# A change to a kernel

A Trainium2 kernel in Tile. Each change is traced through the code before it is run; then its result is given, and at the end why.

## The inputs

From the reference program:

~~~python
D_MODEL = 1024
BATCH = 1
SEQ = 1024
DEPTH = 1
DEC_BATCH = 8
DEC_SEQ = 1
PAST_LEN = 256
PAGE_SIZE = 128
N_HEADS = 16
HEAD_DIM = 64
KV_HEADS = 4
Q_PER_KV = N_HEADS // KV_HEADS
ATTN_SCALE = HEAD_DIM ** -0.5
IDX_HEADS = 8
IDX_DIM = 64
IDX_SCALE = IDX_DIM ** -0.5
IDX_W_SCALE = IDX_HEADS ** -0.5
TOPK_MAX = 256
QBLK = 128
D_SGU = D_MODEL
SGU_GROUPS = 8
SGU_CH = D_SGU // SGU_GROUPS
CHUNK = 128
D_FF = 4 * D_MODEL
PLE_DIM = 256
EPS = 1e-6
IN_SPLITS = (N_HEADS * HEAD_DIM, KV_HEADS * HEAD_DIM, KV_HEADS * HEAD_DIM,
             IDX_HEADS * IDX_DIM, IDX_DIM, IDX_HEADS, D_SGU, D_SGU, D_MODEL, D_MODEL)
IN_WIDTH = sum(IN_SPLITS)
kernel_name = "dsa_gmlp_gated_hybrid_step"
_first_inputs = setup_inputs
_narrow_inputs = setup_inputs
~~~

The reference program's inputs, by name, type and shape:

~~~text
x_prompt: float32 [1, 1024, 1024]
x_sample: float32 [8, 1, 1024]
cache_k: float32 [1, 20, 128, 4, 64]
cache_v: float32 [1, 20, 128, 4, 64]
cache_kidx: float32 [1, 20, 128, 64]
page_table: int32 [8, 2]
p_prompt: float32 [1, 1, 1024, 256]
p_sample: float32 [1, 8, 1, 256]
g_mix: float32 [1, 1024]
w_in: float32 [1, 1024, 6216]
g_q: float32 [1, 64]
g_k: float32 [1, 64]
g_sgu: float32 [1, 1024]
w_s: float32 [1, 8, 128, 128]
b_s: float32 [1, 8, 128]
w_o: float32 [1, 1024, 1024]
g_ffn: float32 [1, 1024]
w_up: float32 [1, 1024, 4096]
w_down: float32 [1, 4096, 1024]
g_ple: float32 [1, 1024]
w_pg: float32 [1, 1024, 1024]
w_p: float32 [1, 256, 1024]
~~~

## The kernel

This version passes the check below. Parts that the changes do not touch are left out, as marked.

~~~python
from contextlib import ExitStack
import concourse.bass as bass
import concourse.tile as tile
from concourse import mybir
from concourse._compat import with_exitstack
from concourse.masks import make_identity
F32 = mybir.dt.float32
F32R = mybir.dt.float32r
I32 = mybir.dt.int32
AF = mybir.ActivationFunctionType
ALU = mybir.AluOpType
PSUM = bass.MemoryType.PSUM
DRAM = bass.MemoryType.DRAM
P = 128
D = 1024
S = 1024
NB = 8
T = S + NB
G = T // 3
KC = D // P
NT = S // P
HQ = 16
HKV = 4
HD = 64
HI = 8
PAST = 256
NPG = 2
LD = PAST + 1
TOPK = 256
TOPK_D = 64
FFB = 8
TH = T // 2
TQ = T // 4
DOWN = [FFB - 1] + list(range(FFB - 1))
EPS = 1e-6
NG, FILL = 2, 3.0
LAT, LAT2, SLACK, S_FIRST, T_LAST = 180.0, 60.0, 0.0, 1.5, 0.1
NSLOT = 37
AHEAD = {"q": -800.0, "k": -800.0, "v": -800.0, "ga": -800.0, "vb": -800.0, "u": -1500.0}
GROUP_NS = 3530.0
TAKEN = -3.2e38
FUTURE = -3.0e38
BETWEEN = -3.1e38
HIDE = -1e30
GROUPS = [(0, G), (G, 2 * G), (2 * G, 3 * G)]
LATE = [(TOPK, TOPK + (T - TOPK) // 2), (TOPK + (T - TOPK) // 2, T)]
class Counted:
    def __init__(self, eng, count):
        self._eng, self._count = eng, count
    def __getattr__(self, name):
        fn = getattr(self._eng, name)
        def call(*args, **kw):
            self._count(name, args, kw)
            return fn(*args, **kw)
        return call
@with_exitstack
def step_kernel(ctx, tc, xT, pT, w_in, w_o, w_up, w_down, w_pg, w_p, gv, gqk, wsT, b_s,
                cache_k, cache_v, cache_ki, pages, yT, kT, kiT, v_nat, vn_nat, vnsT):
    nc = tc.nc
    act, pool, sp = nc.scalar, nc.gpsimd, nc.sync
    clock = {"pe": 0.0, "dve": 0.0, "pump": False}
    def columns(ap):
        n = 1
        for d in ap.shape[1:]:
            n *= d
        return n
    def count_pe(name, args, kw):
        if name == "transpose":
            clock["pe"] += 108.0
        else:
            n = columns(args[2])
            clock["pe"] += n / 2.4 + 3.0 if args[2].dtype == F32R else max(n / 0.6, 215.0)
    def count_dve(name, args, kw):
        out = kw.get("in_values") if name == "match_replace" else kw.get("in_") if name == "max" else None
        if out is None:
            out = kw["out"] if "out" in kw else args[0]
        if not clock["pump"]:
            clock["dve"] = max(clock["dve"], clock["pe"])
        clock["dve"] += 1.05 * columns(out) + 70.0
    pe, dve = Counted(nc.tensor, count_pe), Counted(nc.vector, count_dve)
    cst = ctx.enter_context(tc.tile_pool(name="cst", bufs=1))
    big = ctx.enter_context(tc.tile_pool(name="slots", bufs=1))
    sml = ctx.enter_context(tc.tile_pool(name="small", bufs=1))
    ps = ctx.enter_context(tc.tile_pool(name="ps", bufs=1, space=PSUM))
    drm = ctx.enter_context(tc.tile_pool(name="drm", bufs=1, space=DRAM))
    ctx.enter_context(tc.manual_schedule())
    def slot(name, shape=(P, T), dt=F32):
        return big.tile(list(shape), dt, name=name, tag="s", bufs=NSLOT)
    def part(name):
        return big.tile([P, G], F32, name=name, tag="part", bufs=3)
    def wide(name, dt=F32):
        return big.tile([P, KC, T], dt, name=name, tag="wide", bufs=1)
    def small(name, shape, dt=F32, bufs=1):
        return sml.tile(list(shape), dt, name=name, tag=name, bufs=bufs)
    def bank(name):
        return ps.tile([P, 512], F32, name=name, tag="mm", bufs=4)
    def bank2(name):
        return ps.tile([P, 1024], F32, name=name, tag="big", bufs=2)
# ... lines 99 to 101 left out
    def later(n, fn):
        deferred.append([n, fn])
    def pump(ahead):
        clock["pump"] = True
        while background and clock["dve"] < clock["pe"] + GROUP_NS + ahead:
            try:
                if next(background[0]) is None:
                    break
            except StopIteration:
                background.pop(0)
        clock["pump"] = False
    paced = []
    tiny = []
    def drip():
        if tiny:
            tiny.pop(0)()
    def tick(ahead=None):
        for gen in list(paced):
            if next(gen, None) is None:
                paced.remove(gen)
        due = []
# ... lines 123 to 126 left out
        for d in due:
            deferred.remove(d)
            d[1]()
        while tiny:
            drip()
        if ahead is not None:
            pump(ahead)
    def flush():
        while deferred or tiny:
            while tiny:
                drip()
            tick()
    plan = [(w_in[c], KC, pool if c > 1 else dve) for c in range(w_in.shape[0])]
    plan += [(w_o[c], KC, dve) for c in range(KC)]
    plan += [(w_up[4 * f + c], KC, dve) for f in range(FFB) for c in (0, 2, 1, 3)]
    at_pg = len(plan)
    plan += [(w_pg[c], KC, dve) for c in range(KC)]
    pauses = (w_in.shape[0], at_pg)
    raws, halves = {}, {}
    at = [0]
    def load_weight(n):
        if n < len(plan) and n not in raws:
            src, k, _ = plan[n]
            raws[n] = slot("wraw", [P, k, P])
            sp.dma_start(out=raws[n], in_=src)
    def split_weight(n):
        if n < len(plan) and n not in halves:
            load_weight(n)
            _, k, eng = plan[n]
            hi = slot("whi", [P, k, P], F32R)
            lo = slot("wlo", [P, k, P], F32R)
            act.copy(hi, raws[n])
            eng.tensor_tensor(out=lo, in0=raws[n], in1=hi.bitcast(F32), op=ALU.subtract)
            halves[n] = (hi, lo)
    def weight():
        n = at[0]
        at[0] += 1
        split_weight(n)
        if n + 1 not in pauses:
            split_weight(n + 1)
            if n + 2 not in pauses:
                load_weight(n + 2)
        return halves.pop(n)
    def dense(A, groups=GROUPS, W=None, base=0):
        hi, lo = W or weight()
        n = len(A[0])
        for a, b in groups:
            p = bank("acc")
            for k in range(n):
                for w, x in ((hi, A[0]), (hi, A[1]), (lo, A[0])):
                    mm(p[:, :b - a], w[:, base + k, :], x[k][:, a:b],
                       start=(k == 0 and w is hi and x is A[0]), stop=(k == n - 1 and w is lo))
            yield a, b, p[:, :b - a]
    def dense_in_step(A, jobs, hook=None, lag=0, ks=range(KC)):
        n = len(A[0])
        for step in range(n + lag * (len(jobs) - 1)):
            for j, ((hi, lo), groups, outs) in enumerate(jobs):
                at_ = step - lag * j
                if not 0 <= at_ < n:
                    continue
                k = ks[at_]
                for w, x in ((hi, A[0]), (hi, A[1]), (lo, A[0])):
                    for (a, b), p in zip(groups, outs):
                        mm(p[:, :b - a], w[:, k, :], x[k][:, a:b],
                           start=(at_ == 0 and w is hi and x is A[0]), stop=(at_ == n - 1 and w is lo))
            if hook:
                hook(step)
        return [[(a, b, p[:, :b - a]) for (a, b), p in zip(groups, outs)] for _, groups, outs in jobs]
    def split_scaled(src, hi, lo, g):
        act.activation(hi, src, AF.Copy, scale=g)
        dve.scalar_tensor_tensor(out=lo, in0=src, scalar=g, in1=hi.bitcast(F32),
                                 op0=ALU.mult, op1=ALU.subtract)
    QT = T - 3 * 2 * P
    def token_sums(sq, sel, then, make, wait):
        p = make("hst")
        for j in range(4):
            mm(p[32 * j:32 * j + 32, :QT], sel, sq[:, 2 * P * j:2 * P * j + QT], start=True, stop=True)
        st = part("hss")
        act.copy(st[:, :QT], p[:, :QT])
        def turn():
            t = make("hsp")
            for n in range(2):
                pe.transpose(t[:, n * P:(n + 1) * P], st[:, n * P:(n + 1) * P], ident)
            pe.transpose(t[:NB, 2 * P:3 * P], st[:, 2 * P:QT], ident)
            then(t[:, :2 * P].rearrange("p (s j c) -> p j s c", s=2, j=4), t[:NB, 2 * P + 96:3 * P])
        wait(1, turn)
    def by_pairs(a):
        return a.rearrange("p (j s) -> p j s", s=2)
    def inv_rms(sq, n, name, then, make=bank2, wait=later):
        r = small(name, [P, NT + 1])
        pool.memset(r, 1.0)
        def power(prompt, new):
            dve.tensor_scalar(by_pairs(r[:, :NT]), prompt[:, :, :, 0], 1.0 / n, EPS, op0=ALU.mult, op1=ALU.add)
            dve.tensor_scalar(r[:NB, NT:], new[:, 0:1], 1.0 / n, EPS, op0=ALU.mult, op1=ALU.add)
            pool.tensor_tensor(out=r, in0=r, in1=half[:, :NT + 1], op=ALU.pow)
            then(r)
        token_sums(sq, ones, power, make, wait)
    def along_tokens(r, name):
        R = slot(name)
        p = bank2("rb")
        for t in range(NT):
            pe.transpose(p[:, t * P:(t + 1) * P], r[:, t:t + 1].to_broadcast([P, P]), ident)
        q = bank2("rbd")
        pe.transpose(q[:, :NB], r[:NB, NT:NT + 1].to_broadcast([NB, P]), ident[:NB, :NB])
        act.copy(R[:, :S], p)
        act.copy(R[:, S:], q[:, :NB])
        return R
    def across(out, col):
        n = col.shape[0]
        mm(out, col.to_broadcast([n, 64]), ident[:n, :n], start=True, stop=True)
# ... lines 237 to 239 left out
    sp.dma_start(out=raws[0][:, :FIRST], in_=w_in[0][:, :FIRST])
    gvt = cst.tile([P, 4, KC], F32, name="gvt")
    act.dma_start(out=gvt, in_=gv)
    for a, b in GROUPS:
        sp.dma_start(out=x0s[0][:, a:b], in_=xT[0][:, a:b])
    sp.dma_start(out=x0s[1], in_=xT[1])
    sp.dma_start(out=raws[0][:, FIRST:], in_=w_in[0][:, FIRST:])
    for k in range(2, KC):
        if k == W1_AT:
            load_weight(1)
        sp.dma_start(out=x0s[k], in_=xT[k])
    load_weight(2)
    gqkt = cst.tile([P, 2], F32, name="gqkt")
    sp.dma_start(out=gqkt, in_=gqk)
    ident = cst.tile([P, P], F32, name="ident")
    make_identity(nc, ident)
    ones = cst.tile([P, 32], F32, name="ones")
    pool.memset(ones, 1.0)
    half = cst.tile([P, 18], F32, name="half")
    pool.memset(half, -0.5)
    pair = cst.tile([P, 32], F32, name="pair")
# ... lines 261 to 264 left out
    for _ in range(WARM):
        mm(warm[:, :P], ident, ident, start=True, stop=True)
    halves[0] = slot("whi", [P, KC, P], F32R), slot("wlo", [P, KC, P], F32R)
    def split_first(ks):
        hi, lo = halves[0]
        act.copy(hi[:, ks], raws[0][:, ks])
        dve.tensor_tensor(out=lo[:, ks], in0=raws[0][:, ks], in1=hi[:, ks].bitcast(F32), op=ALU.subtract)
    def square_input(k):
        if k % 2:
            act.activation(x0s[k], x0s[k], AF.Square)
        else:
            pool.tensor_tensor(out=x0s[k], in0=x0s[k], in1=x0s[k], op=ALU.mult)
# ... lines 277 to 295 left out
    X = (xh, xl)
    gq8 = cst.tile([P, 1], F32, name="gq8")
# ... lines 298 to 306 left out
    def split_heads(q, a, b, p, then=None):
        for h in range(2):
            o = 64 * h
            act.copy(q[h][o:o + 64, a:b], p[o:o + 64])
        if then:
            then()
        for h in range(2):
            o, x = 64 * h, 64 - 64 * h
            dve.tensor_tensor(out=q[h][x:x + 64, a:b], in0=p[o:o + 64], in1=q[h][o:o + 64, a:b].bitcast(F32),
                              op=ALU.subtract)
    def index_queries(c, a, b, p):
        split_heads(qis[2 * c:2 * c + 2], a, b, p)
        if b == T:
            dve.tensor_copy(dqi[:, c, :], p[:, b - a - NB:])
    def input_norm():
        inv_rms(accsq, D, "r_x", lambda r: (norm.update(r=r), later(1, input_norm_along)))
    def input_norm_along():
        norm["R"] = along_tokens(norm["r"], "R_x")
        norm["r2"], norm["r2w"] = small("r2", [P, NT + 1]), small("r2w", [P, NT + 1])
        dve.tensor_tensor(out=norm["r2"], in0=norm["r"], in1=norm["r"], op=ALU.mult)
        dve.tensor_scalar(norm["r2w"], norm["r2"], HI ** -0.5 * HD ** -0.5, None, op0=ALU.mult)
        later(1, index_keys)
        later(2, index_weights)
    def index_keys():
        dve.tensor_tensor(out=kis[0:64, :], in0=kraw[0:64, :], in1=norm["R"][0:64, :], op=ALU.mult)
        sp.dma_start(out=kiT, in_=kis[0:64, :])
        pool.tensor_copy(kid, kis[0:64, S:])
        kih, kil = slot("kih", dt=F32R), slot("kil", dt=F32R)
        key_split.extend([kih, kil])
        act.copy(kih[0:64, :], kis[0:64, :])
        act.copy(kih[64:128, :], kis[0:64, :])
        dve.tensor_tensor(out=kil[0:64, :], in0=kis[0:64, :], in1=kih[0:64, :].bitcast(F32), op=ALU.subtract)
        act.copy(kil[64:128, :], kil[0:64, :].bitcast(F32))
    def index_weights():
        r2w = norm["r2w"]
        p = bank2("wit")
        for t in range(NT):
            pe.transpose(p[:, t * 64:(t + 1) * 64], kraw[64:128, t * P:(t + 1) * P], ident[64:128, 64:128])
        pe.transpose(p[:NB, 512:576], kraw[64:128, S:T], ident[64:128, 64:128])
        dve.tensor_tensor(out=wi[:, :NT, :], in0=p[:, :512].rearrange("p (t c) -> p t c", c=64)[:, :, :HI],
                          in1=r2w[:, :NT].unsqueeze(2).to_broadcast([P, NT, HI]), op=ALU.mult)
        dve.tensor_tensor(out=wi[:NB, NT, :], in0=p[:NB, 512:512 + HI],
                          in1=r2w[:NB, NT:].to_broadcast([NB, HI]), op=ALU.mult)
    at[0] = 2
# ... lines 351 to 363 left out
    r, R, r2 = norm["r"], norm["R"], norm["r2"]
# ... lines 365 to 367 left out
    def mask_tile(i):
        L = (i + 1) * P
        if i not in (2, 4):
            return slot("mask", [P, L])
        if not packs:
            packs[0] = slot("mask", [P, 1024])
        return packs[0][:, :L] if i == 2 else packs[0][:, 1024 - L:]
    def score_tiles(tiles):
        behind = None
        n = 0
        for i in tiles:
            L = (i + 1) * P
# ... lines 380 to 390 left out
                def behind(m=m, rl=rl, h=h, i=i, L=L):
                    if h == 0:
                        dve.tensor_scalar(m, rl, wi[:, i, h:h + 1], None, op0=ALU.mult)
                    else:
                        dve.scalar_tensor_tensor(out=m, in0=rl, scalar=wi[:, i, h:h + 1], in1=m,
                                                 op0=ALU.mult, op1=ALU.add)
                    if h == HI - 1:
                        pool.affine_select(out=m[:, L - P:], in_=m[:, L - P:], pattern=[[-1, P]],
                                           compare_op=ALU.is_ge, fill=FUTURE, base=0, channel_multiplier=1)
                        scored.add(i)
# ... lines 401 to 406 left out
    def take_round(m, rows=P):
        m8 = small("m8", [P, 8], bufs=4)
        dve.max(out=m8[:rows], in_=m)
        return lambda: dve.match_replace(out=m, in_to_replace=m8[:rows], in_values=m, imm_value=TAKEN)
    steps_done = {}
    def left(tiles):
        return TOPK // 4 + 2 - steps_done.get(tiles, 0)
    def take_tiles(tiles):
        while not all(i in scored for i in tiles):
            yield None
        for _ in range(TOPK // 8):
# ... lines 418 to 431 left out
    msgu_d = drm.tile([P, NT, T], F32, name="msgu_d")
    sga_d = drm.tile([P, NT, T], F32, name="sga_d")
    q_d = drm.tile([2, P, KC, S], F32, name="q_d")
    ks_d = drm.tile([HKV // 2, 2, P, S], F32, name="ks_d")
    def head_scale(sq, f, then=None):
        def sums():
            pool.memset(f, 1.0)
            token_sums(sq, pair, factor, bank, later)
        def factor(prompt, new):
            dve.tensor_tensor(out=f[:, :NT].rearrange("p (j s) h -> p j s h", s=2), in0=prompt[:, :, :, :2],
                              in1=by_pairs(r2[:, :NT]).unsqueeze(3).to_broadcast([P, NT // 2, 2, 2]), op=ALU.mult)
            dve.tensor_tensor(out=f[:NB, NT], in0=new[:, :2], in1=r2[:NB, NT:].to_broadcast([NB, 2]), op=ALU.mult)
            dve.tensor_scalar(f, f, 1.0 / HD, EPS, op0=ALU.mult, op1=ALU.add)
            pool.tensor_tensor(out=f, in0=f, in1=half.rearrange("p (t h) -> p t h", h=2), op=ALU.pow)
        def scale():
            dve.tensor_tensor(out=f, in0=f, in1=r.unsqueeze(2).to_broadcast([P, NT + 1, 2]), op=ALU.mult)
            if then:
                then()
# ... lines 450 to 453 left out
    def square_heads(c, sq, a, b, p):
        act.activation(sq[:, a:b], p, AF.Square)
        if b == T:
            act.copy(dq[:, c, :], p[:, S - a:])
# ... lines 458 to 514 left out
        sp.dma_start(out=v_nat[:S, c * P:(c + 1) * P].rearrange("(n p) c -> p n c", p=P), in_=vt)
# ... lines 516 to 521 left out
    def project_values():
        for c in range(HKV // 2):
            vr = slot("vr")
            for a, b, p in dense(X):
                act.copy(vr[:, a:b], p)
                tick(AHEAD["v"])
            later(3, lambda c=c, vr=vr: value_block(c, vr))
    od = small("od", [P, KC, NB])
    def decode():
        pt = small("pt", [P, NB * NPG], I32)
        sp.dma_start(out=pt, in_=bass.AP(tensor=pages.tensor, offset=pages.offset, ap=[[0, P], [1, NB * NPG]]))
# ... lines 533 to 536 left out
        def page(out, cache, j):
            pool.indirect_dma_start(out=out, out_offset=None, in_=cache,
                                    in_offset=bass.IndirectOffsetOnAxis(ap=idx[:, j:j + 1], axis=0))
# ... lines 540 to 551 left out
        wd = drm.tile([NB, HI], F32, name="wd")
        sp.dma_start(out=wd, in_=wi[:NB, NT, :])
        wc = small("wc", [NB * HI, 1])
        sp.dma_start(out=wc, in_=wd.rearrange("b (h o) -> (b h) o", o=1))
# ... lines 556 to 622 left out
        def gather(b, cache):
            pgs[b] = t = slot("pg", [P, 4, HKV * HD])
            for j in range(4):
                page(t[:, j, :], cache, b * NPG + j)
# ... lines 627 to 697 left out
        for _ in range(4):
# ... lines 699 to 718 left out
        sp.dma_start(out=sga_d[:, g, :], in_=sg)
# ... lines 720 to 733 left out
    sp.dma_start(out=wst, in_=wsT)
# ... lines 735 to 737 left out
    sp.dma_start(out=bh, in_=bass.AP(tensor=b_s.tensor, offset=b_s.offset, ap=[[0, P], [1, NT * P]]))
    later(4, lambda: act.activation(bh, bh, AF.Copy, scale=0.5))
    w00 = small("w00", [P, NT])
    sp.dma_start(out=w00, in_=bass.AP(tensor=wsT.tensor, offset=wsT.offset, ap=[[0, P], [P, NT]]))
# ... lines 742 to 745 left out
    def value_norm():
        inv_rms(vacc, D, "r_v", lambda r: (rv.__setitem__(0, r), later(1, more)))
        def more():
            pd = bank2("rvd")
            pe.transpose(pd[:, :NB], rv[0][:NB, NT:].to_broadcast([NB, P]), ident[:NB, :NB])
            act.copy(rvd, pd[:, :NB])
            mix_in(0)
    mixed = {}
    def mix_in(g):
        vg = vba[:, g, :]
        p = bank2("vt")
        for n in range(NT):
            pe.transpose(p[:, n * P:(n + 1) * P], vg[:, n * P:(n + 1) * P], ident)
        vn = slot("vn", [P, NT, P])
        dve.tensor_tensor(out=vn, in0=p.rearrange("p (n c) -> p n c", c=P),
                          in1=rv[0][:, :NT].unsqueeze(2).to_broadcast([P, NT, P]), op=ALU.mult)
        sp.dma_start(out=vn_nat[:, g * P:(g + 1) * P].rearrange("(n p) c -> p n c", p=P), in_=vn)
        dve.tensor_tensor(out=vnd[:, g, :], in0=vg[:, S:], in1=rvd, op=ALU.mult)
        later((1, 4, 2)[(g > 0) + (g == NT - 1)], lambda: mix_out(g, vn))
    def mix_out(g, vn):
        p = bank2("mix")
        for n in range(NT):
            mm(p[:, n * P:(n + 1) * P], vn[:, n, :], wst[:, g, :], start=True, stop=True)
        mixed[g] = mx = slot("mx")
        dve.scalar_tensor_tensor(out=mx[:, :S].rearrange("p (n t) -> p n t", t=P),
                                 in0=p.rearrange("p (n t) -> p n t", t=P), scalar=0.5,
                                 in1=bh[:, g, :].unsqueeze(1).to_broadcast([P, NT, P]),
                                 op0=ALU.mult, op1=ALU.add)
        dve.tensor_scalar(mx[:, S:], vnd[:, g, :], w00[:, g:g + 1], bh[:, g, 0:1], op0=ALU.mult, op1=ALU.add)
    khd, kld = {}, {}
    def load_keys(c):
        o = (c % 2) * 64
        for n, d in enumerate((khd, kld)):
            d[c] = slot("kh", [P, S], F32R)
            for x in (0, 64):
                sp.dma_start(out=d[c].bitcast(F32)[x:x + 64], in_=ks_d[c // 2, n, o:o + 64])
    qsts = {}
    def load_queries(i):
        qsts[i] = [slot("qst", [P, KC, P], F32R) for _ in range(2)]
        for h in range(2):
            sp.dma_start(out=qsts[i][h].bitcast(F32), in_=q_d[h, :, :, i * P:(i + 1) * P])
    order = [7, 0, 4, 3, 5, 1, 6, 2]
    us = {}
    def sgu_u(g):
        us[g] = u = slot("u")
        for a, b, p in dense(X):
            dve.tensor_tensor(out=u[:, a:b], in0=p, in1=R[:, a:b], op=ALU.mult)
            act.activation(u[:, a:b], u[:, a:b], AF.Gelu_apprx_tanh)
            tick(AHEAD["u"])
    def sgu_gate(g, groups=GROUPS, W=None):
        u, mx = us.pop(g), mixed.pop(g)
        for a, b, p in dense(X, groups, W):
            sg = part("sg")
            dve.tensor_tensor(out=sg, in0=p, in1=R[:, a:b], op=ALU.mult)
            act.activation(sg, sg, AF.Tanh, scale=0.5)
            dve.scalar_tensor_tensor(out=mx[:, a:b], in0=sg, scalar=1.0, in1=mx[:, a:b],
                                     op0=ALU.add, op1=ALU.mult)
            tick(AHEAD["u"])
        if groups is GROUPS:
            later(2, lambda: gate_out(g, u, mx))
        return u, mx
    def gate_out(g, u, mx):
        pool.tensor_tensor(out=u, in0=u, in1=mx, op=ALU.mult)
        sp.dma_start(out=msgu_d[:, g, :], in_=u)
# ... lines 810 to 825 left out
    sp.dma_start(out=vnsT, in_=vnd)
# ... lines 827 to 836 left out
        def __init__(self, eng, ns, fn, deps=(), prio=0.0, lag=0.0):
            self.eng = (eng,) if isinstance(eng, str) else eng
            self.ns = ns if isinstance(ns, tuple) else (ns,)
            self.fn, self.prio, self.lag = fn, prio, lag
            self.deps = [d for d in deps if d is not None]
            self.end = None
            self.on = None
            ops.append(self)
        def start(self, n, free):
            t = free[self.eng[n]]
            for d in self.deps:
                t = max(t, d.end + d.lag + (LAT if d.on != self.eng[n] else 0.0 if d.on == "PE" else LAT2))
            return t
    def emit():
        free = dict.fromkeys(engines, 0.0)
        todo = list(ops)
        while todo:
# ... lines 854 to 864 left out
            o.fn(engines[o.on])
            todo.remove(o)
        return max(free.values())
    prev = None
    for a, b in GROUPS[NG:]:
        rest = {}
        def project(eng, k, a, b, rest):
            if k == 0:
                rest["p"] = bank("acc")
            hi, lo = W_last
            for w, x in ((hi, X[0]), (hi, X[1]), (lo, X[0])):
                mm(rest["p"][:, :b - a], w[:, k, :], x[k][:, a:b], start=(k == 0 and w is hi and x is X[0]),
                   stop=(k == KC - 1 and w is lo))
        def scaled(eng, a, b, rest):
            rest["sg"] = part("sg")
            eng.tensor_tensor(out=rest["sg"], in0=rest["p"][:, :b - a], in1=R[:, a:b], op=ALU.mult)
        def gate(eng, rest):
            eng.activation(rest["sg"], rest["sg"], AF.Tanh, scale=0.5)
        def times(eng, a, b, rest):
            eng.scalar_tensor_tensor(out=mx_last[:, a:b], in0=rest["sg"], scalar=1.0, in1=mx_last[:, a:b],
                                     op0=ALU.add, op1=ALU.mult)
        for k in range(KC):
            prev = Op("PE", 441.0, lambda e, k=k, a=a, b=b, rest=rest: project(e, k, a, b, rest), [prev], FILL)
        o = Op("DVE", 430.0, lambda e, a=a, b=b, rest=rest: scaled(e, a, b, rest), [prev], -9.0)
        o = Op("ACT", 380.0, lambda e, rest=rest: gate(e, rest), [o], -9.0)
# ... lines 890 to 896 left out
    for tiles in pairs:
        rounds = [i for i in tiles if i not in done]
        if rounds:
            gen = takers[tiles]
# ... lines 901 to 909 left out
    def query_ops(i, deps, prio):
        q_ops[i] = [Op("SP", 120.0, lambda e: load_queries(i), deps, prio, lag=3000.0 if deps else 6000.0)]
    def unit_ops(n, i, c):
        L = (i + 1) * P
# ... lines 914 to 920 left out
        def load(eng):
            env["ga"], env["ms"] = small("ga", [P, 2, P], bufs=3), small("ms", [P, 2, P], bufs=3)
            eng.dma_start(out=env["ga"], in_=sga_d[:, 2 * c:2 * c + 2, cols])
            eng.dma_start(out=env["ms"], in_=msgu_d[:, 2 * c:2 * c + 2, cols])
        ld = Op("SP", 120.0, load, [back3, gated_out if c == HKV - 1 else None], prio, lag=3000.0)
        def scores(eng, hs):
            room = bank2("sc")
            for n, h in enumerate(hs):
                p = env["sc", h] = room[:, 512 * n:] if n else room
                lhs = qsts[i][h % 2][:, 2 * c + h // 2, :]
                for a in range(0, L, 512):
                    b = min(L, a + 512)
                    mm(p[:, a:b], lhs, khd[c][:, a:b], start=True, stop=False)
                    mm(p[:, a:b], lhs, kld[c][:, a:b], start=False, stop=True)
        def masked(eng, h):
            if h == 0:
                env["mx"], env["sum"] = small("mx4", [P, 8], bufs=4), small("sm4", [P, 4], bufs=4)
            if h % per == 0:
                env["room"] = slot("p", [P, per, L])
            s = env["room"][:, h % per, :]
            env["p"].append(s)
            eng.tensor_tensor_reduce(out=s, in0=env["sc", h][:, :L], in1=mask[i], scale=1.0, scalar=FUTURE,
                                     op0=ALU.add, op1=ALU.max, accum_out=env["mx"][:, h:h + 1])
        def bias(eng, h):
            sc = s_q[:, 2 * c + h // 2, i, h % 2:h % 2 + 1]
            eng.scalar_tensor_tensor(out=env["mx"][:, 4 + h:5 + h], in0=env["mx"][:, h:h + 1], scalar=-1.0, in1=sc,
                                     op0=ALU.mult, op1=ALU.mult)
        def exponential(eng, h):
            s = env["p"][h]
            sc = s_q[:, 2 * c + h // 2, i, h % 2:h % 2 + 1]
            eng.activation(s, s, AF.Exp, bias=env["mx"][:, 4 + h:5 + h], scale=sc, accum_out=env["sum"][:, h:h + 1])
        exps = []
        some = 2 if L <= 512 else 1
# ... lines 954 to 964 left out
        def inverse(eng):
            rc = small("rc4", [P, 4], bufs=2)
            eng.reciprocal(rc, env["sum"])
            env["rx"] = small("rx", [P, 4, 64], bufs=1)
            eng.tensor_copy(env["rx"], rc.unsqueeze(2).to_broadcast([P, 4, 64]))
        iv = Op("DVE", 430.0, inverse, exps + [back2], prio + 0.2)
        def along(eng):
            env["po"] = bank("po")
            for a in range(2):
                eng.transpose(env["po"][:, 256 + a * P:256 + (a + 1) * P],
                              env["rx"][:, 2 * a:2 * a + 2].rearrange("p a b -> p (a b)"), ident)
        def gated(eng):
            env["g2"] = small("g2", [P, 2, P], bufs=2)
            eng.tensor_tensor(out=env["g2"], in0=env["po"][:, 256:].rearrange("p (a t) -> p a t", a=2),
                              in1=env["ga"], op=ALU.mult)
        al = Op("PE", 220.0, along, [iv, back2], prio + 0.2)
        gt = Op("DVE", 340.0, gated, [al, ld], prio + 0.2)
        def turn(eng, j):
            env["pp", j] = pp = bank("pp")
            for h in range(4):
                eng.transpose(pp[:, h * P:(h + 1) * P], env["p"][h][:, j * P:(j + 1) * P], ident)
        def keep(eng, j):
            env["pt", j] = pt = big.tile([P, 2, 2, P], F32, name="pt", tag="pt", bufs=3)
            src = env["pp", j].rearrange("p (a b t) -> p a b t", a=2, b=2)
            if eng is act:
                eng.copy(pt, src)
            else:
                eng.tensor_copy(pt, src)
        def values(eng, j):
            pt = env["pt", j]
            for h in range(2):
                mm(env["po"][h * 64:(h + 1) * 64, :256], vts[c // 2][:, j, (c % 2) * HD:(c % 2 + 1) * HD],
                   pt[:, :, h, :], start=(j == 0), stop=(j == i))
# ... lines 998 to 1007 left out
        def merge(eng):
            eng.tensor_tensor(out=env["g2"], in0=env["po"][:, :256].rearrange("p (a t) -> p a t", a=2),
                              in1=env["g2"], op=ALU.mult)
        def add(eng):
            eng.tensor_tensor(out=m[:, 2 * c:2 * c + 2, cols], in0=env["g2"], in1=env["ms"], op=ALU.add)
        mg = Op("DVE", 340.0, merge, [pv_ops[-1]], prio - 0.5)
        ends.append(Op("Pool", 700.0, add, [mg], prio))
    for n, (i, c) in enumerate(units):
        if i not in q_ops:
            query_ops(i, [lasts[n - 4]] if n >= 4 else [], n - 8.0)
        unit_ops(n, i, c)
    def new_rows(eng):
        ga, ms = small("gad", [P, KC, NB]), small("msd", [P, KC, NB])
        sp.dma_start(out=ga, in_=sga_d[:, :, S:])
        sp.dma_start(out=ms, in_=msgu_d[:, :, S:])
        eng.tensor_tensor(out=od, in0=od, in1=ga, op=ALU.mult)
        eng.tensor_tensor(out=m[:, :, S:], in0=od, in1=ms, op=ALU.add)
    new = Op("Pool", 500.0, new_rows, [lasts[2], gated_out], 2.0)
    Op("SP", 60.0, lambda e: load_weight(at[0]), [lasts[-8]], 0.0)
    mh, ml = [None] * KC, [None] * KC
    def m_hi(eng, k):
        mh[k] = slot("mh", dt=F32R)
        eng.copy(mh[k], m[:, k, :])
    def m_lo(eng, k):
        ml[k] = slot("ml", dt=F32R)
        eng.tensor_tensor(out=ml[k], in0=m[:, k, :], in1=mh[k].bitcast(F32), op=ALU.subtract)
    sw = Op("ACT", 950.0, lambda e: split_weight(at[0]), [lasts[-5]], len(units) - 5.0, lag=1000.0)
    for k in range(KC):
        done_ = [e for e, (i, c) in zip(ends, units) if c == k // 2] + [new]
        hi = Op("ACT", 960.0, lambda e, k=k: m_hi(e, k), done_ + [sw], len(units) - 4.0 + k // 2 + 1.5)
        Op("DVE", 1150.0, lambda e, k=k: m_lo(e, k), [hi], len(units) - 4.0 + k // 2 + 1.5)
    emit()
    x1_d = drm.tile([P, KC, T], F32, name="x1_d")
# ... lines 1041 to 1043 left out
    for k in range(KC):
        sp.dma_start(out=x1[k], in_=xT[k])
    def in_step(A, hook=None, W=None, ks=range(KC)):
        return dense_in_step(A, [(W or weight(), GROUPS, [bank("acc") for _ in GROUPS])], hook, ks=ks)[0]
    class Norm:
        def __init__(self, gi, name, x):
            self.gi, self.name, self.x = gi, name, x
            self.hi, self.lo = [None] * KC, [None] * KC
            self.acc = slot("acc")
            self.n = 0
        def square(self, k):
            self.n += 1
            if self.n == 1:
                act.activation(self.acc, self.x[k], AF.Square)
            else:
                sq = slot("sq")
                act.activation(sq, self.x[k], AF.Square)
                eng = dve if self.n == KC else pool
                eng.tensor_tensor(out=self.acc, in0=self.acc, in1=sq, op=ALU.add)
        def split(self, k):
            self.hi[k], self.lo[k] = slot("nh", dt=F32R), slot("nl", dt=F32R)
            split_scaled(self.x[k], self.hi[k], self.lo[k], gvt[:, self.gi, k:k + 1])
        def keep(self, r):
            self.r = r
        def hook(self, k):
            if k == 3:
                inv_rms(self.acc, D, "r_" + self.name, self.keep, wait=lambda n, fn: setattr(self, "turn", fn))
            if k == 4:
                self.turn()
            if k == KC - 1:
                self.R = along_tokens(self.r, "R_" + self.name)
    M = (mh, ml)
    n1 = Norm(2, "1", x1)
    for k in range(KC):
        for a, b, p in (dense(M) if k else in_step(M, W=W0)):
            dve.tensor_tensor(out=x1[k][:, a:b], in0=p, in1=x1[k][:, a:b], op=ALU.add)
        sp.dma_start(out=x1_d[:, k, :], in_=x1[k])
        if k < 6:
            n1.square(k)
            n1.split(k)
    for k in (6, 7):
        n1.split(k)
        n1.square(k)
    X1 = (n1.hi, n1.lo)
    h_d = drm.tile([FFB - 1, 7, 2, P, 2, TH], F32, name="h_d")
    e_d = drm.tile([P, KC, T], F32, name="e_d")
    hw = wide("hw")
    own_ops = {}
    pieces = []
    def operands(f, j, row):
        b11, b12 = hw[:, row, :TH], hw[:, row, TH:]
        b21, b22 = hw[:, row + 1, :TH], hw[:, row + 1, TH:]
        t1, t2 = hw[:, row + 2, :TH], hw[:, row + 2, TH:]
        t3, t4 = hw[:, row + 3, :TH], hw[:, row + 3, TH:]
        def less(out, x, y):
            return lambda: dve.tensor_tensor(out=out, in0=x, in1=y, op=ALU.subtract)
        def keep(i, src):
            def piece():
                op = slot("hop", [P, 2, TH], F32R)
                act.copy(op[:, 0], src)
                dve.tensor_tensor(out=op[:, 1], in0=src, in1=op[:, 0].bitcast(F32), op=ALU.subtract)
                if f == DOWN[0]:
                    own_ops[i, j] = op
                else:
                    sp.dma_start(out=h_d[f, i, :, :, j, :].rearrange("h p t -> p h t"), in_=op.bitcast(F32))
            return piece
        return [keep(0, b11), less(t1, b12, b11), keep(1, t1), keep(2, b21), keep(3, b22), less(t3, b22, b12),
                keep(4, t3), less(t2, b22, t1), keep(5, t2), less(t4, b21, t2), keep(6, t4)]
    for f in range(FFB):
        for j in range(2):
            row = 4 * j
            for q, c in enumerate((j, j + 2)):
                h = hw[:, row + q, :]
                for a, b, p in (dense(X1) if f + j + q else in_step(X1, n1.hook)):
                    z = part("z")
                    act.activation(z, p, AF.Relu)
                    pool.tensor_tensor(out=h[:, a:b], in0=z, in1=z, op=ALU.mult)
                    for _ in range(2):
                        if pieces:
                            pieces.pop(0)()
            while pieces:
                pieces.pop(0)()
            pieces = operands(f, j, row)
    R2 = n1.R
    pool.tensor_tensor(out=R2, in0=R2, in1=R2, op=ALU.mult)
    def embed(g, between=None):
        ph, pl = [], []
        for k in range(2):
            e = slot("pe")
            sp.dma_start(out=e, in_=pT[k])
            h, l = slot("ph", dt=F32R), slot("pl", dt=F32R)
            act.copy(h, e)
            dve.tensor_tensor(out=l, in0=e, in1=h.bitcast(F32), op=ALU.subtract)
            ph.append(h)
            pl.append(l)
        raw = slot("pwraw", [P, 4, 2, P])
        hi, lo = slot("pwhi", [P, 4, 2, P], F32R), slot("pwlo", [P, 4, 2, P], F32R)
        sp.dma_start(out=raw, in_=w_p[4 * g:4 * g + 4].rearrange("c p k m -> p c k m"))
        act.copy(hi, raw)
        dve.tensor_tensor(out=lo, in0=raw, in1=hi.bitcast(F32), op=ALU.subtract)
        def project():
            for n in range(4):
                e = slot("e")
                for a, b, p in dense((ph, pl), W=(hi[:, n], lo[:, n])):
                    act.activation(e[:, a:b], p, AF.Copy, scale=0.5)
                sp.dma_start(out=e_d[:, 4 * g + n, :], in_=e)
        return project
    steps = [(f, o) for f in DOWN for o in range(4)]
    draw, dhalf, ds = {}, {}, {}
    def down_load(n):
        if n < len(steps):
            f, o = steps[n]
            draw[n] = slot("draw", [P, 4, 2, P])
            sp.dma_start(out=draw[n], in_=w_down[f, o])
    def down_sums(n):
        if n < len(steps):
            w = draw[n]
            a11, a12, a22, a21 = (w[:, q] for q in range(4))
            ds[n] = s_ = slot("ds", [P, 4, 2, P])
            pool.tensor_tensor(out=s_[:, 0], in0=a21, in1=a22, op=ALU.add)
            pool.tensor_tensor(out=s_[:, 1], in0=s_[:, 0], in1=a11, op=ALU.subtract)
            pool.tensor_tensor(out=s_[:, 2], in0=a11, in1=a21, op=ALU.subtract)
            pool.tensor_tensor(out=s_[:, 3], in0=a12, in1=s_[:, 1], op=ALU.subtract)
    def down_hi(n, part_):
        if n < len(steps):
            src = ds[n] if part_ else draw[n][:, :3]
            k = 4 if part_ else 3
            hi = slot("dhi", [P, k, 2, P], F32R)
            act.copy(hi, src)
            dhalf[n, part_] = [hi, None]
    def down_lo(n, part_):
        if n < len(steps):
            src = ds.pop(n) if part_ else draw[n][:, :3]
            k = 4 if part_ else 3
            hi = dhalf[n, part_][0]
            lo = slot("dlo", [P, k, 2, P], F32R)
            dve.tensor_tensor(out=lo, in0=src, in1=hi.bitcast(F32), op=ALU.subtract)
            dhalf[n, part_][1] = lo
    ops = {DOWN[0]: own_ops}
    def load_op(f, i):
        if f is None:
            return
        hl = [slot("hop", [P, 2, TH], F32R) for _ in range(2)]
        for h in range(2):
            sp.dma_start(out=hl[h].bitcast(F32), in_=h_d[f, i, h])
        d = ops.setdefault(f, {})
        for j in range(2):
            d[i, j] = (hl[0][:, j], hl[1][:, j])
    def right(f, i, j):
        op = ops[f][i, j]
        return op if isinstance(op, tuple) else (op[:, 0], op[:, 1])
    class Pair:
        def __init__(self, name, one):
            self.one = one
            if one:
                t = bank2(name)
                self.at = [t[:, 512 * s:512 * s + TQ] for s in range(2)]
                self.all = t.rearrange("p (s c) -> p s c", s=2)[:, :, :TQ]
            else:
                self.at = [bank(name)[:, :TQ] for _ in range(2)]
        def to(self, out, first):
            views = [(out.rearrange("p (s c) -> p s c", s=2), self.all)] if self.one else \
                [(out[:, TQ * s:TQ * s + TQ], self.at[s]) for s in range(2)]
            for o, p in views:
                if first:
                    act.copy(o, p)
                else:
                    dve.tensor_tensor(out=o, in0=p, in1=o, op=ALU.add)
    def product(n, f, i, w, pair, start):
        hi, lo = dhalf[n, w[0]]
        hi, lo = hi[:, w[1]], lo[:, w[1]]
        for j in range(2):
            xh, xl = right(f, i, j)
            for l, x in ((hi, xh), (hi, xl), (lo, xh)):
                for s in range(2):
                    mm(pair.at[s], l[:, j, :], x[:, TQ * s:TQ * s + TQ],
                       start=(start and j == 0 and l is hi and x is xh),
                       stop=(j == 1 and l is lo), skip_group_check=not start)
    A11, A12, A22 = (0, 0), (0, 1), (0, 2)
    S1, S2, S3, S4 = (1, 0), (1, 1), (1, 2), (1, 3)
    down_load(0)
    down_load(1)
    first_embed = embed(0)
    down_sums(0)
    for part_ in range(2):
        down_hi(0, part_)
        down_lo(0, part_)
    first_embed()
    while pieces:
        pieces.pop(0)()
    acc = wide("acc")
    u2s = [slot("u2", [P, 2, TH]) for _ in range(2)]
    n2 = None
    for n, (f, o) in enumerate(steps):
        down_load(n + 2)
        first, last = f == DOWN[0], f == DOWN[-1]
        follows = None if last else DOWN[DOWN.index(f) + 1]
        c11, d12 = acc[:, 2 * o, :TH], acc[:, 2 * o, TH:]
        c21, c22 = acc[:, 2 * o + 1, :TH], acc[:, 2 * o + 1, TH:]
        u2 = u2s[o // 2][:, o % 2]
        if o == 1:
            for i in range(2):
                load_op(follows, i)
        if last and o == 0:
            n2 = Norm(3, "2", [acc[:, 2 * (k % 4) + k // 4, :] for k in range(KC)])
        if last:
            xr = [slot("xr") for _ in range(2)]
            for h in range(2):
                sp.dma_start(out=xr[h], in_=x1_d[:, o + 4 * h, :])
        def free(i):
            if o == 3 and i > 1:
                load_op(follows, i)
        a = Pair("pa", True)
        product(n, f, 0, A11, a, True)
        a.to(u2, first)
        d = Pair("pd", True)
        product(n, f, 1, S1, d, True)
        d.to(c22, first)
        down_sums(n + 1)
        down_hi(n + 1, 0)
        product(n, f, 2, A12, a, False)
        a.to(c11, first)
        free(2)
        product(n, f, 3, S4, d, False)
        d.to(d12, first)
        free(3)
        down_lo(n + 1, 0)
        down_hi(n + 1, 1)
        c = Pair("pc", False)
        product(n, f, 4, S3, c, True)
        c.to(c22, False)
        free(4)
        b = Pair("pb", False)
        product(n, f, 5, S2, b, True)
        b.to(u2, False)
        free(5)
        down_lo(n + 1, 1)
        product(n, f, 6, A22, c, False)
        c.to(c21, first)
        free(6)
        dhalf.pop((n, 0))
        dhalf.pop((n, 1))
        draw.pop(n)
        if o == 3:
            ops.pop(f)
        if last:
            dve.tensor_tensor(out=d12, in0=d12, in1=u2, op=ALU.add)
            both = acc[:, 2 * o + 1, :].rearrange("p (s c) -> p s c", s=2)
            dve.tensor_tensor(out=both, in0=both, in1=u2.unsqueeze(1).to_broadcast([P, 2, TH]), op=ALU.add)
            for h in range(2):
                k = o + 4 * h
                x = n2.x[k]
                dve.tensor_tensor(out=x, in0=x, in1=R2, op=ALU.mult)
                (pool if o < 3 else dve).tensor_tensor(out=x, in0=x, in1=xr[h], op=ALU.add)
                n2.square(k)
            for k in ((), (0, 4), (1, 5), ())[o]:
                n2.split(k)
    last_embed = embed(1)
    load_weight(at_pg)
    load_weight(at_pg + 1)
    for k in (2, 6, 3, 7):
        n2.split(k)
    split_weight(at_pg)
    last_embed()
    X2 = (n2.hi, n2.lo)
    x2 = n2.x
    for k in range(KC):
        e = slot("e")
        sp.dma_start(out=e, in_=e_d[:, k, :])
        z = slot("y")
        for a, b, p in (dense(X2) if k else in_step(X2, n2.hook, ks=[0, 4, 1, 5, 2, 6, 3, 7])):
            dve.tensor_tensor(out=z[:, a:b], in0=p, in1=n2.R[:, a:b], op=ALU.mult)
            act.activation(z[:, a:b], z[:, a:b], AF.Tanh, scale=0.5)
            dve.scalar_tensor_tensor(out=z[:, a:b], in0=z[:, a:b], scalar=1.0, in1=e[:, a:b],
                                     op0=ALU.add, op1=ALU.mult)
            eng = dve if k == KC - 1 else pool
            eng.tensor_tensor(out=z[:, a:b], in0=z[:, a:b], in1=x2[k][:, a:b], op=ALU.add)
            if k == KC - 1:
                sp.dma_start(out=yT[k][:, a:b], in_=z[:, a:b])
        if k < KC - 1:
            sp.dma_start(out=yT[k], in_=z)
def kernel(x_prompt, x_sample, cache_k, cache_v, cache_kidx, page_table, p_prompt, p_sample, g_mix, w_in,
           g_q, g_k, g_sgu, w_s, b_s, w_o, g_ffn, w_up, w_down, g_ple, w_pg, w_p):
    import numpy as np
    import concourse.bacc as bacc
    from concourse.bass_utils import run_bass_kernel_spmd
    def lay(a):
        return np.ascontiguousarray(np.asarray(a))
    def chunks(w):
        k, m = w.shape
        return lay(w.reshape(k // P, P, m // P, P).transpose(2, 1, 0, 3))
    def feature_major(a, b):
        a = np.concatenate([np.asarray(a).reshape(S, -1), np.asarray(b).reshape(NB, -1)], 0)
        return lay(a.T.reshape(-1, P, T))
# ... lines 1338 to 1344 left out
    w_in_t = chunks(np.concatenate([first, wqi, wq, wk, wv, wga, wvb] + ugb, 1))
    wd = np.asarray(w_down)[0].reshape(FFB, 2, 2, P, 2, 4, P).transpose(0, 5, 3, 4, 1, 2, 6)
    wd = np.stack([wd[:, :, :, a, b] for a, b in ((0, 0), (0, 1), (1, 1), (1, 0))], 3)
    gvec = np.stack([np.asarray(g)[0].reshape(KC, P) for g in (g_mix, g_sgu, g_ffn, g_ple)], 0)
    ins = {
# ... lines 1350 to 1358 left out
        "gqk": lay(np.stack([np.tile(np.asarray(g)[0], 2) for g in (g_q, g_k)], 1)),
# ... lines 1360 to 1371 left out
    args = {n: nc.dram_tensor(n, a.shape, mybir.dt.from_np(a.dtype), kind="ExternalInput").ap()
            for n, a in ins.items()}
    args.update({n: nc.dram_tensor(n, s, F32, kind="ExternalOutput").ap() for n, s in outs.items()})
# ... lines 1375 to 1377 left out
    def token_major(a):
        return np.asarray(a).reshape(-1, T).T
# ... lines 1380 to 1389 left out
~~~

## The check

Each version is built for the chip and then run in the instruction-level simulator with its race detector on. The run must end, and the outputs must be finite and agree with the reference within bounds. A version can fail by a data race, a semaphore race, a deadlock, NaN or inf, wrong values, a read of memory that it has not written, or a refusal by the build. The simulator fills memory that was never written with NaN and refuses most reads of bytes that still belong to an earlier tile. Tile gives a tile its slot at its first write; tiles of one tag take their slots in the order in which the code first writes them, while other ready work may be reordered; a deadlock over slots is found when the kernel is built.

## Change 1, to the kernel above

~~~diff
--- before.py
+++ after.py
@@ -32,6 +32,7 @@
 TH = T // 2
 TQ = T // 4
 DOWN = [FFB - 1] + list(range(FFB - 1))
+X1_AT = 12
 EPS = 1e-6
 NG, FILL = 2, 3.0
 LAT, LAT2, SLACK, S_FIRST, T_LAST = 180.0, 60.0, 0.0, 1.5, 0.1
@@ -1109,24 +1110,7 @@
             return piece
         return [keep(0, b11), less(t1, b12, b11), keep(1, t1), keep(2, b21), keep(3, b22), less(t3, b22, b12),
                 keep(4, t3), less(t2, b22, t1), keep(5, t2), less(t4, b21, t2), keep(6, t4)]
-    for f in range(FFB):
-        for j in range(2):
-            row = 4 * j
-            for q, c in enumerate((j, j + 2)):
-                h = hw[:, row + q, :]
-                for a, b, p in (dense(X1) if f + j + q else in_step(X1, n1.hook)):
-                    z = part("z")
-                    act.activation(z, p, AF.Relu)
-                    pool.tensor_tensor(out=h[:, a:b], in0=z, in1=z, op=ALU.mult)
-                    for _ in range(2):
-                        if pieces:
-                            pieces.pop(0)()
-            while pieces:
-                pieces.pop(0)()
-            pieces = operands(f, j, row)
-    R2 = n1.R
-    pool.tensor_tensor(out=R2, in0=R2, in1=R2, op=ALU.mult)
-    def embed(g, between=None):
+    def embed(g):
         ph, pl = [], []
         for k in range(2):
             e = slot("pe")
@@ -1141,13 +1125,13 @@
         sp.dma_start(out=raw, in_=w_p[4 * g:4 * g + 4].rearrange("c p k m -> p c k m"))
         act.copy(hi, raw)
         dve.tensor_tensor(out=lo, in0=raw, in1=hi.bitcast(F32), op=ALU.subtract)
-        def project():
-            for n in range(4):
-                e = slot("e")
-                for a, b, p in dense((ph, pl), W=(hi[:, n], lo[:, n])):
-                    act.activation(e[:, a:b], p, AF.Copy, scale=0.5)
-                sp.dma_start(out=e_d[:, 4 * g + n, :], in_=e)
-        return project
+        def project(n):
+            e = slot("e")
+            for a, b, p in dense((ph, pl), W=(hi[:, n], lo[:, n])):
+                act.activation(e[:, a:b], p, AF.Copy, scale=0.5)
+                yield
+            sp.dma_start(out=e_d[:, 4 * g + n, :], in_=e)
+        return [project(n) for n in range(4)]
     steps = [(f, o) for f in DOWN for o in range(4)]
     draw, dhalf, ds = {}, {}, {}
     def down_load(n):
@@ -1179,6 +1163,27 @@
             lo = slot("dlo", [P, k, 2, P], F32R)
             dve.tensor_tensor(out=lo, in0=src, in1=hi.bitcast(F32), op=ALU.subtract)
             dhalf[n, part_][1] = lo
+    for f in range(FFB):
+        for j in range(2):
+            row = 4 * j
+            for q, c in enumerate((j, j + 2)):
+                h = hw[:, row + q, :]
+                for a, b, p in (dense(X1) if f + j + q else in_step(X1, n1.hook)):
+                    z = part("z")
+                    dve.tensor_tensor(out=z, in0=p, in1=n1.R[:, a:b], op=ALU.mult)
+                    act.activation(z, z, AF.Relu)
+                    pool.tensor_tensor(out=h[:, a:b], in0=z, in1=z, op=ALU.mult)
+                    for _ in range(2):
+                        if pieces:
+                            pieces.pop(0)()
+                if f == FFB - 1 and j and not q:
+                    first_embed = embed(0)
+                    down_load(0)
+                    down_load(1)
+                    down_sums(0)
+            while pieces:
+                pieces.pop(0)()
+            pieces = operands(f, j, row)
     ops = {DOWN[0]: own_ops}
     def load_op(f, i):
         if f is None:
@@ -1221,14 +1226,14 @@
                        stop=(j == 1 and l is lo), skip_group_check=not start)
     A11, A12, A22 = (0, 0), (0, 1), (0, 2)
     S1, S2, S3, S4 = (1, 0), (1, 1), (1, 2), (1, 3)
-    down_load(0)
-    down_load(1)
-    first_embed = embed(0)
-    down_sums(0)
-    for part_ in range(2):
-        down_hi(0, part_)
-        down_lo(0, part_)
-    first_embed()
+    for n in range(2):
+        pieces.pop(0)()
+    halving = [lambda i=i, part_=part_: i(0, part_) for part_ in range(2) for i in (down_hi, down_lo)]
+    for block in first_embed:
+        for _ in block:
+            for todo in (halving, pieces):
+                if todo:
+                    todo.pop(0)()
     while pieces:
         pieces.pop(0)()
     acc = wide("acc")
@@ -1246,13 +1251,16 @@
                 load_op(follows, i)
         if last and o == 0:
             n2 = Norm(3, "2", [acc[:, 2 * (k % 4) + k // 4, :] for k in range(KC)])
-        if last:
-            xr = [slot("xr") for _ in range(2)]
-            for h in range(2):
-                sp.dma_start(out=xr[h], in_=x1_d[:, o + 4 * h, :])
+        add_x1 = n - X1_AT if 0 <= n - X1_AT < KC else None
+        if add_x1 is not None:
+            xr = slot("xr")
+            r = 2 * ((o + 2) % 4) + add_x1 // 4
+            sp.dma_start(out=xr, in_=x1_d[:, r // 2 + 4 * (r % 2), :])
         def free(i):
             if o == 3 and i > 1:
                 load_op(follows, i)
+        if last and o:
+            n2.split(o - 1)
         a = Pair("pa", True)
         product(n, f, 0, A11, a, True)
         a.to(u2, first)
@@ -1267,6 +1275,8 @@
         product(n, f, 3, S4, d, False)
         d.to(d12, first)
         free(3)
+        if last and o:
+            n2.split(o + 3)
         down_lo(n + 1, 0)
         down_hi(n + 1, 1)
         c = Pair("pc", False)
@@ -1284,27 +1294,28 @@
         dhalf.pop((n, 0))
         dhalf.pop((n, 1))
         draw.pop(n)
+        if add_x1 is not None:
+            pool.tensor_tensor(out=acc[:, r, :], in0=acc[:, r, :], in1=xr, op=ALU.add)
         if o == 3:
             ops.pop(f)
         if last:
             dve.tensor_tensor(out=d12, in0=d12, in1=u2, op=ALU.add)
             both = acc[:, 2 * o + 1, :].rearrange("p (s c) -> p s c", s=2)
             dve.tensor_tensor(out=both, in0=both, in1=u2.unsqueeze(1).to_broadcast([P, 2, TH]), op=ALU.add)
-            for h in range(2):
-                k = o + 4 * h
-                x = n2.x[k]
-                dve.tensor_tensor(out=x, in0=x, in1=R2, op=ALU.mult)
-                (pool if o < 3 else dve).tensor_tensor(out=x, in0=x, in1=xr[h], op=ALU.add)
+            if o == 0:
+                last_embed = embed(1)
+            if o == 1:
+                load_weight(at_pg)
+                load_weight(at_pg + 1)
+            for k in (o, o + 4):
                 n2.square(k)
-            for k in ((), (0, 4), (1, 5), ())[o]:
-                n2.split(k)
-    last_embed = embed(1)
-    load_weight(at_pg)
-    load_weight(at_pg + 1)
-    for k in (2, 6, 3, 7):
+            for block in [last_embed.pop(0) for _ in range((0, 1, 1, 2)[o])]:
+                for _ in block:
+                    pass
+            if o == 2:
+                split_weight(at_pg)
+    for k in (3, 7):
         n2.split(k)
-    split_weight(at_pg)
-    last_embed()
     X2 = (n2.hi, n2.lo)
     x2 = n2.x
     for k in range(KC):
~~~

### Trace

**1. The diff, hunk by hunk.**
- `X1_AT = 12` is a new constant.
- The up loop moves below `down_lo`. `z` (tag `part`, 3 bufs) is now first written by `dve.tensor_tensor(out=z, in0=p, in1=n1.R[:, a:b])` from a `mm` bank. The squaring of `R2` is gone.
- In the trip f=7, j=1, q=0, `embed(0)`, two `down_load` calls and `down_sums(0)` are issued early (tag `s`, 37 slots).
- `embed` returns four generators, one tile `e` each.
- After the loop, `halving` and `pieces` are drained between the embed groups.
- In the down loop, `xr` is one slot at n=12..19, added to `acc[:, r, :]` by Pool.
- In the last f, `n2.split(o - 1)` comes before product 0 and `n2.split(o + 3)` after product 3.
- At step ends, `embed(1)` sits at o=0, two `load_weight` calls at o=1 and `split_weight(at_pg)` at o=2, with embed blocks spread 0, 1, 1, 2.
- The calls after the loop shrink to splits 3 and 7.

**2. Arithmetic of the scale.** Previously `R2 * relu(p)^2` was formed after the down product, one factor per token column. Now `relu(p*R)^2` feeds it. R is an inverse root mean square and positive, so the two agree. Is `n1.R` set before its first read? `in_step` returns only after `hook(7)` has assigned `self.R`, so it is. The operands are one PSUM and one SBUF tensor on VectorE, 344 columns each, which is legal.

**3. The x1 add.** n=12 gives o=0, add_x1=0, r=4, x1 chunk 2. n=15 gives o=3, r=2, chunk 1. n=16 gives r=5, chunk 6. n=19 gives r=3, chunk 5. The rows come out as 4, 6, 0, 2, 5, 7, 1, 3, each once. `n2.x[k]` is row `2*(k%4)+k//4`, which inverts `r//2 + 4*(r%2)`. Later writes to those rows only add, and the first writes were at n=0..3. The values hold. `x1_d` was filled in the w_o loop.

**4. The early embed.** Can slots run out in the trip f=7, j=1? Live when q=0 ends: X1 16, R 1, the next weight 2, the current weight up to 2, four `own_ops`, total 25. The embed adds 9, the draws 2 and `ds` 1, making 37 with nothing released. The remaining three `own_ops` need the `pe` pair, `pwraw` and the old weight to be released. All their readers are earlier in the code, so this fits.

**5. The drain after the loop.** Of 11 pieces, two are popped first. The 12 yields then take 4 halvings (hi0, lo0, hi1, lo1) and the other 9. The lambdas bind `i` and `part_` by default. Live slots are 14+4+2+2+1+4 plus a few `e`, about 31. `wide("acc")` comes after the last read of `hw`. Closed.

**6. Middle of the down loop, n=13.** Hops 14 plus 4 for the following f, draws 3, `ds` 1, `dhalf` 8, `u2` 2 and `xr` 1 make 33. It fits.

**7. Last f, n=28 and n=29.** At the end of n=28: hops 14, u2 2, dhalf(29) 4, draw(30) 1, giving 21. The embed adds 9, of which 6 stay; then `n2.acc` 1. So n=29 starts at 28.
- draw(31): 29. `split(0)`: 31. ds(30): 32. hi(30,0): 33. `split(4)`: 35.
- lo(30,0): 36, then draw(30) goes, 35. hi(30,1): 36. lo(30,1): 37.

That is exactly full, and dhalf(29) releases after it. At the end, the two raw weights of `load_weight(at_pg)` and `load_weight(at_pg + 1)` are taken.

**8. n=30, o=2.** Live at its start: hops 14 (read again at o=3), `u2s[1]` 1, dhalf(30) 4, draw(31) 1, embed 6 (one block of four done), `n2.acc` 1, splits 0 and 4 with 4, raws 2. Total 33. Then in code order:
- `n2.split(1)`: 35.
- ds(31): 36. hi(31,0): 37.
- `n2.split(5)` needs two more: 39.
- lo(31,0) needs another: 40, freeing draw(31) only afterwards. hi(31,1) and lo(31,1) follow.

What can free slots at `split(5)`? Hops are needed at o=3; the embed, splits and raws are read after `split(5)` as well. Only dhalf(30) remains, and its readers are products 4, 5 and 6.

**9. Can the wait be met by TensorE alone?** Products 4 and 5 use `pc` and `pb`, two `mm` banks each, so both can run while ScalarE and VectorE are held at `split(5)`. Product 5 is the last reader of dhalf(30,1), which returns two slots. `split(5)` gets them, and the count is again 37.

Next in VectorE code order is `down_lo(n + 1, 0)`, whose slot can come only from dhalf(30,0), last read by `product(n, f, 6, A22, c, False)`. That product accumulates into the `pc` banks, so it must follow the read in `c.to(c22, False)`. That read is a VectorE instruction placed after `down_lo(n + 1, 0)`.

So, if VectorE keeps code order, down_lo waits for product 6, product 6 waits for `c.to`, and `c.to` waits behind down_lo. The cycle closes. The Trainium skill's PSUM page states that the VectorE queue is strict FIFO, so nothing at run time breaks it.

**10. Can the builder break it?** If other ready VectorE work is moved ahead, `c.to(c22, False)` could go first, product 6 would run, and two slots would come back. The kernel, however, enters `tc.manual_schedule()` and orders its engines by hand with `later`, `Op` and `emit`. The w_o loop is a hint: `if k < 6` postpones splits 6 and 7 until the `mh`/`ml` slots can go, as would be done if code order governs slot use. This escape stays possible but unproven.

**11. n=31 and afterwards.** At the end of n=30 there are 36 live, and `split_weight(at_pg)` wants two with its raw freed only after. Products 0 and 1 of n=31 are the last readers of hops 0 and 1 and need no later VectorE work, so this wait can be met. Splits 2 and 6 then follow on released hops.

**12. Weighing.** The scale, row mapping, generator drain and early embed all close. The fault met first is the slot demand at n=30: splits 1 and 5, six embed tiles and two raw weights sit beside 14 hops, and down_lo for step 31 waits on a release that stands behind it. With hand ordering kept, the build should find a slot deadlock; only reordering on VectorE would save the version.

Verdict before the run: it deadlocks (chance of passing: 30 in 100).

### Result

The version deadlocked.

~~~text
DeadlockException: Deadlock detected!
Tile dlo_17655 (needed by I-17656, InstTensorTensor from kernel.py::55) is waiting for a slot of tag 's' of pool 'slots' (bufs=37); all of that tag's slots are held by acc_17287, dhi_17464, dhi_17623, dlo_17496, draw_17425, ds_17618, hop_16914, hop_16915, hop_16918, hop_16919, hop_17200, hop_17201, hop_17217, hop_17218, hop_17241, hop_17242, hop_17261, hop_17262, hop_17281, hop_17282, nh_17427, nh_17492, nh_17586, nh_17651, nl_17428, nl_17493, nl_17587, nl_17652, ph_17405, ph_17411, pl_17406, pl_17412, pwhi_17416, pwlo_17417, u2_13844, wraw_17550, wraw_17552.
If the tiles on a line above must be live at the same time, raise bufs= for their tag or give some of them another tag.
  line 1386, in kernel: with tile.TileContext(nc) as tc:
~~~

## Trying a fix

Steps 8 and 9 found it: `dlo_17655` is `down_lo(31, 0)`; the 37 holders include `dhi_17464`, `dlo_17496`, both new split pairs and `wraw_17550`, `wraw_17552`. `split(5)` must follow product 6, and the second raw weight must wait, so that no release lies behind its claimant.

~~~diff
--- before.py
+++ after.py
@@ -1276,6 +1276,4 @@
         d.to(d12, first)
         free(3)
-        if last and o:
-            n2.split(o + 3)
         down_lo(n + 1, 0)
         down_hi(n + 1, 1)
@@ -1292,4 +1290,6 @@
         c.to(c21, first)
         free(6)
+        if last and o:
+            n2.split(o + 3)
         dhalf.pop((n, 0))
         dhalf.pop((n, 1))
@@ -1307,5 +1307,4 @@
             if o == 1:
                 load_weight(at_pg)
-                load_weight(at_pg + 1)
             for k in (o, o + 4):
                 n2.square(k)
@@ -1315,4 +1314,6 @@
             if o == 2:
                 split_weight(at_pg)
+            if o == 3:
+                load_weight(at_pg + 1)
     for k in (3, 7):
         n2.split(k)
~~~

Step n=30 now starts at 32: `split(1)` 34, `ds` 35, `dhi` 36, `dlo` 37, then `draw` returns one; after product 6 `split(5)` reaches 35, and `split_weight(at_pg)` peaks at 37. At n=31 `split(2)` asks for 38, but product 0 frees two hops without later VectorE work. What remains is that one wait on TensorE, and a race or wrong value that the deadlock hid; both look unlikely. Chance of passing: 88 in 100.

The patched version passed the check.

The run confirms that the slot cycle is gone and that no second fault stood behind it; the patched version was not run on a chip. The patch cures the fault. It moves `n2.split(o + 3)` from before products 4 to 6 to after them, and the load of the second raw weight from the end of step o=1 to the end of step o=3.

The try's "no release lies behind its claimant" is false: as its forecast says, `split(2)` at n=31 waits for product 0, written later. Neither "must" is proven, as no run tested either move alone; by the count, either move alone might also have done.

## Why change 1 failed

The rule comes from the check's text and the message: a tile takes its slot at its first write, in code order within its tag, and a cycle over slots stops the build. A release may come from later work on another engine. It may not come from work that needs a later first write of the same tag, nor, where the waiting engine keeps code order as VectorE did here, from work that needs a later instruction of that engine.

Before the change, `embed(1)` and the two raw weights came after the loop, and the splits inside it came at step ends, after product 6.

On a chip. The build stops while the instructions are being ordered, so no program exists and nothing reaches a chip.

The trace in hindsight. Steps 8 and 9 decided it: 33 on entry, 37 at hi(31,0), split 5 served by dhalf(30,1), then down_lo stuck.

Step 6 is false in "draws 3" and "make 33". At n=13, draw(13) had its last reader, `down_lo(n + 1, 0)`, in step 12. Two draws remain, so that sum is at most 32.

Step 7 is false in "That is exactly full, and dhalf(29) releases after it". `product(n, f, 5, S2, b, True)`, the last reader of dhalf(29,1), and `b.to(u2, False)`, the VectorE read of its result, both stand before `down_lo(n + 1, 1)`. Two slots are therefore back by lo(30,1), and the count there is at most 35; only dhalf(29,0) is released later, by product 6.

Step 10 left a doubt, which the result settles in one respect: no reordering moved `c.to` ahead of `down_lo`. Why the w_o loop postpones splits 6 and 7 stays open. Step 11's waits were not reached in the failing version. In the patched version the wait of `split(2)` on released hops remains by the count, and the pass agrees that it can be met.

To carry over. When tile writes are moved into a pipelined step with a full slot tag, list the holders at each first write. For each slot that must come free, check whether its last reader waits, directly or through other engines, on a later first write of the same tag or on an instruction that the waiting engine runs only afterwards.
